# A change to a kernel

A Trainium2 kernel in Tile. Each change is traced through the code before it is run; then its result is given, and at the end why.

## The inputs

From the reference program:

~~~python
D_MODEL = 1024
BATCH = 1
SEQ = 1024
DEPTH = 1
DEC_BATCH = 1
DEC_SEQ = 32
PAST_LEN = 512
CHUNK = 64
N_META = 16
Q_BLOCK = 128
N_GROUPS = 4
GROUP_W = D_MODEL // N_GROUPS
HEAD_DIM = 64
N_HEADS = GROUP_W // HEAD_DIM
LRU_BLOCKS = 4
LRU_BW = GROUP_W // LRU_BLOCKS
LRU_C = 8.0
CONV_W = 4
D_FF = 2816
FFN_CONV = 3
ALPHA = (2.0 * DEPTH) ** 0.25
BETA_INIT = (8.0 * DEPTH) ** -0.25
LN_EPS = 1e-5
RMS_EPS = 1e-6
IN_SPLITS = (GROUP_W, GROUP_W,
             GROUP_W, GROUP_W, GROUP_W, N_HEADS,
             GROUP_W, GROUP_W, GROUP_W,
             GROUP_W, GROUP_W, GROUP_W, N_HEADS, N_HEADS, GROUP_W)
D_IN = 12 * GROUP_W + 3 * N_HEADS
STATE_NAMES = ('lru_conv', 'lru_h', 'fox_k', 'fox_v', 'fox_logf', 'sb_k', 'sb_v', 'dn_conv', 'dn_S', 'ffn_conv')
kernel_name = 'hybrid_streaming_encoder_step'
_first_inputs = setup_inputs
_narrow_inputs = setup_inputs
~~~

The reference program's inputs, by name, type and shape:

~~~text
x_prompt: float32 [1, 1024, 1024]
x_sample: float32 [1, 32, 1024]
state_lru_conv: float32 [1, 1, 3, 256]
state_lru_h: float32 [1, 1, 256]
cache_fox_k: float32 [1, 1, 512, 4, 64]
cache_fox_v: float32 [1, 1, 512, 4, 64]
cache_fox_logf: float32 [1, 1, 512, 4]
cache_sb_k: float32 [1, 1, 512, 4, 64]
cache_sb_v: float32 [1, 1, 512, 4, 64]
state_dn_conv: float32 [1, 1, 3, 768]
state_dn_S: float32 [1, 1, 4, 64, 64]
state_ffn_conv: float32 [1, 1, 2, 2816]
meta_tokens: float32 [16, 1024]
ln_in_g: float32 [1024]
ln_in_b: float32 [1024]
w_in: float32 [1, 1024, 3084]
b_in: float32 [1, 3084]
lru_conv_w: float32 [1, 4, 256]
lru_conv_b: float32 [1, 256]
lru_w_a: float32 [1, 4, 64, 64]
lru_b_a: float32 [1, 256]
lru_w_x: float32 [1, 4, 64, 64]
lru_b_x: float32 [1, 256]
lru_lambda: float32 [1, 256]
dn_conv_w: float32 [1, 4, 768]
dn_a_log: float32 [1, 4]
dn_dt_bias: float32 [1, 4]
dn_norm_g: float32 [1, 64]
grp_norm_g: float32 [1, 3, 256]
w_o: float32 [1, 1024, 1024]
ln1_g: float32 [1, 1024]
ln1_b: float32 [1, 1024]
ffn_w_in: float32 [1, 1024, 5632]
ffn_conv_w: float32 [1, 3, 2816]
ffn_conv_b: float32 [1, 2816]
ffn_w_out: float32 [1, 2816, 1024]
ln2_g: float32 [1, 1024]
ln2_b: float32 [1, 1024]
~~~

## The kernel

This version passes the check below. Parts that the changes do not touch are left out, as marked.

~~~python
import math
from itertools import chain
from contextlib import ExitStack, contextmanager
import concourse.bass as bass
import concourse.tile as tile
from concourse import mybir
F32 = mybir.dt.float32
F32R = mybir.dt.float32r
I32 = mybir.dt.int32
AF = mybir.ActivationFunctionType
OP = mybir.AluOpType
AX = mybir.AxisListType
P = 128
D = 1024
NS = 32
NM = 16
SEQ = 1024
T = NS + NM + SEQ
# ... lines 19 to 21 left out
DFF = 2816
NFT = DFF // P
ALPHA = 2.0 ** 0.25
LN_EPS = 1e-5
RMS_EPS = 1e-6
NEG = -1e30
UW = 1080
TB = [(0, 48)] + [(48 + 128 * i, 128) for i in range(8)]
CH = [(0, 304), (304, 384), (688, 384)]
CHTB = [(0, 1, 2), (3, 4, 5), (6, 7, 8)]
C_LRU_X, C_LRU_G = 0, 256
C_FQ, C_FK, C_FV, C_FF = 512, 768, 1024, 1280
C_SQ, C_SK, C_SV = 1284, 1540, 1796
C_DQ, C_DK, C_DV, C_DAB, C_DG = 2052, 2308, 2564, 2820, 2828
def AP(t, offset, ap):
    return bass.AP(tensor=t.tensor, offset=t.offset + offset, ap=ap)
class Gen:
    def __init__(self, tc, ins, outs, ctx):
        self.tc, self.nc, self.I, self.O, self.ctx = tc, tc.nc, ins, outs, ctx
        self.n = 0
        self.tab_users = []
        self.mmi, self.wide = 0, True
        tp = lambda name, bufs, **k: ctx.enter_context(tc.tile_pool(name=name, bufs=bufs, **k))
        self.cp = tp("cp", 1)
        self.wp = tp("wp", 2)
        self.tp = tp("tp", 2)
        self.hp = tp("hp", 1)
# ... lines 49 to 54 stand in the diff
        self.n += 1
        return f"{s}_{self.n}"
    def C(self, shape, name, dt=F32):
        return self.cp.tile(shape, dt, name=name, tag=name)
    def slots(self, U, E=0, X=0):
        if self.ups:
            self.ups.close()
        self.ups = ExitStack()
# ... lines 63 to 70 stand in the diff
    def X(self, *a):
        return self.U(*a, tag="X") if len(a) == 3 else self.U(a[0], F32, UW, "X")
    def S(self, shape, tag, bufs=2, dt=F32):
        return self.tp.tile(shape, dt, name=self.nm(tag), tag=tag, bufs=bufs)
    def H(self, name, w=384, dt=F32):
        return self.hp.tile([P, 384], dt, name=self.nm(name), tag="h1", bufs=NH1)[:, :w]
    def S1(self, name, n=256):
        return self.tp.tile([P, 256], F32, name=self.nm(name), tag="s1", bufs=NS1)[:, :n]
    def psum(self, single, pairs):
        if self.banks:
            self.banks.close()
        self.banks = ExitStack()
        self.pq = self.banks.enter_context(self.tc.tile_pool(name=self.nm("pq"), bufs=2, space=bass.MemoryType.PSUM,
                                                              reuse_waits="tile"))
        self.nps, self.npw = single, pairs
    def PS(self, name="ps"):
        return self.pq.tile([P, 512], F32, name=self.nm(name), tag="ps", bufs=self.nps)
    def PW(self, name="pw"):
        return self.pq.tile([P, 2, 512], F32, name=self.nm(name), tag="pw", bufs=self.npw)
    def MM(self, name="mm"):
        self.mmi = (self.mmi + 1) % 8
        if self.wide and self.mmi >= 2:
            return self.PS()
        return self.pp.tile([P, 512], F32, name=self.nm(name), tag="mm", bufs=2)
    def act(self, out, in_, f, bias=0.0, scale=1.0, **k):
        if f == AF.Copy:
            return self.nc.scalar.activation(out, in_, f, scale=scale, **k)
# ... lines 98 to 104 left out
    def first(self):
        p = self.tc.cur_priority
        self.tc.cur_priority = p - 100000
        yield
# ... lines 109 to 139 left out
    def rsqrt_s(self, out, v, tmp):
# ... lines 141 to 144 left out
        for _ in range(3):
# ... lines 146 to 149 left out
    def pack(self, rows, parts, q):
        o, pos = 0, {}
        for i, (name, off, k) in enumerate(parts):
# ... lines 153 to 157 left out
        nc, I = self.nc, self.I
# ... lines 159 to 190 left out
    def consts1(self):
# ... lines 192 to 206 left out
        for i, c in enumerate((C_FQ, C_FQ + P, C_SQ, C_SQ + P)):
            self.ts(self.bin8[:, i:i + 1], self.bin[c], 0.125, None, OP.mult)
    def consts_load(self):
        nc, I = self.nc, self.I
# ... lines 211 to 223 left out
        self.n1, _ = self.pack(self.r1, parts1, [nc.sync])
# ... lines 225 to 244 left out
    def ln_load(self, ci):
        nc, I = self.nc, self.I
        for tb in CHTB[ci]:
            t0, n = TB[tb]
            x = self.xs[tb]
            if tb == 0:
                nc.sync.dma_start(x[:NS, :], AP(I["x_sample"], 0, [[D, NS], [1, D]]))
                nc.sync.dma_start(x[NS:NS + NM, :], I["meta_tokens"])
            else:
                nc.sync.dma_start(x, AP(I["x_prompt"], (tb - 1) * P * D, [[D, P], [1, D]]))
    def ln_in(self, ci):
# ... lines 256 to 259 left out
        for i, tb in enumerate(CHTB[ci]):
# ... lines 261 to 269 left out
        for i, tb in enumerate(CHTB[ci]):
# ... lines 271 to 275 left out
    def ln_turn(self, ci):
        nc = self.nc
        c0, cw = CH[ci]
        for f in range(8):
# ... lines 280 to 287 left out
            hi, lo = self.hT[0][f][:, c0:c0 + cw], self.hT[1][f][:, c0:c0 + cw]
            nc.vector.tensor_copy(hi, hs[:, :cw])
            self.tt(lo, hs[:, :cw], hi.bitcast(F32), OP.subtract, nc.vector if f % 4 == 3 else nc.gpsimd)
    def split_w(self, src, ap, n, m, after=None):
        nc = self.nc
        w = n * m
        st = self.wp.tile([P, 512], F32, name=self.nm("wst"), tag="wst", bufs=NWS)[:, :w]
        hi = self.wp.tile([P, 512], F32R, name=self.nm("whi"), tag="whi", bufs=NWH)[:, :w]
        lo = self.wp.tile([P, 512], F32R, name=self.nm("wlo"), tag="wlo", bufs=NWH)[:, :w]
# ... lines 297 to 302 left out
    def load_w(self, src, ld, row, nk, col, after=None):
# ... lines 304 to 311 left out
    def load_rows(self, src, row, nk, c0, w, ld=D):
# ... lines 313 to 317 left out
            for i in range(n):
                H.append(hi[:, w * i:w * i + w])
                L.append(lo[:, w * i:w * i + w])
        return H, L
    def proj_units(self, c, evac):
        wh, wl = self.load_w(self.I["w_in"], 3084, 0, 8, c)
        for ci, (c0, cw) in enumerate(CH):
            ps = self.MM()
            yield from self.dense_units(ps, wh, wl, self.hT[0], self.hT[1], c0, cw)
            evac(ps, ci, c0, cw)
    def dense_units(self, ps, whi, wlo, xh, xl, c0, cw):
        n = len(xh)
        for k in range(n):
            self.mm(ps[:, :cw], whi[k], xh[k][:, c0:c0 + cw], k == 0, False)
            self.mm(ps[:, :cw], whi[k], xl[k][:, c0:c0 + cw], False, False)
            self.mm(ps[:, :cw], wlo[k], xh[k][:, c0:c0 + cw], False, k == n - 1)
            if k % 2:
                yield
    def dense_chunk(self, *a):
        for _ in self.dense_units(*a):
            pass
    def proj(self, *a):
        for _ in self.proj_units(*a):
            pass
    def proj_t(self, key):
        for _ in self.proj_t_units(key):
            pass
# ... lines 345 to 354 stand in the diff
        w = sum(x[1] for x in pieces)
        if key == "g":
            hi, lo = [], []
            for half in range(2):
                h = self.U("wvh", F32R, 4 * w).rearrange("p (k m) -> p k m", k=4)
                l = self.U("wvl", F32R, 4 * w).rearrange("p (k m) -> p k m", k=4)
                for k in range(4):
                    st = self.wp.tile([P, 512], F32, name=self.nm("wst"), tag="wst", bufs=NWS)[:, :w]
                    o = 0
                    for c, m in pieces:
                        nc.sync.dma_start(st[:, o:o + m], AP(I["w_in"], (half * 512 + k * P) * 3084 + c, [[3084, P], [1, m]]))
                        o += m
                    self.act(h[:, k], st, AF.Copy)
                    self.tt(l[:, k], st, h[:, k].bitcast(F32), OP.subtract, nc.gpsimd)
                    hi.append(h[:, k])
                    lo.append(l[:, k])
        else:
            hi, lo = self.load_rows(I["w_in"], 0, 8, pieces[0][0], w, 3084)
        dr = self.dp.tile([9, P, 256], F32, name="vd" + key, tag="vd" + key)
        self.vd[key] = dr
        nx = w - 256
        if nx:
            ex = self.ex = self.C([P, 9, nx], "ex")
            nc.vector.memset(ex, 0.0)
        bias = self.H("bias_v", w)
        o = 0
        for c, k in pieces:
            nc.scalar.dma_start(bias[:, o:o + k], AP(I["b_in"], c, [[0, P], [1, k]]))
            o += k
        for tb, (t0, n) in enumerate(TB):
            ps = self.MM()
            for k in range(8):
                xh, xl = self.hT[0][k][:, t0:t0 + n], self.hT[1][k][:, t0:t0 + n]
                wh, wl = hi[k], lo[k]
                self.mm(ps[:n, :w], xh, wh, k == 0, False)
                self.mm(ps[:n, :w], xl, wh, False, False)
                self.mm(ps[:n, :w], xh, wl, False, k == 7)
                if k % 3 == 2:
                    yield
# ... lines 394 to 465 left out
    def lru_blocks(self):
# ... lines 467 to 470 left out
        for f in range(2):
            for i, nme in enumerate(("lru_w_a", "lru_w_x")):
# ... lines 473 to 482 left out
    def lru_begin(self):
        self.lru_w_in = []
        self.lru_xp = [self.U("lx") for _ in range(2)]
# ... lines 486 to 489 left out
    def lru_x(self, ci):
        c0, cw = CH[ci]
        for f, xp in enumerate(self.lru_xp):
            ps = self.MM()
            self.dense_chunk(ps, *self.lru_w_in[f], *self.hT, c0, cw)
            self.order(self.evac_pad(xp, 3, ps, ci, c0, cw, self.bin[P * f]), self.ln_act)
    def lru(self):
# ... lines 497 to 499 left out
        self.lru_g = [self.U("lg", F32, T) for _ in range(2)]
# ... lines 501 to 530 left out
    def lru_scan(self):
# ... lines 532 to 538 left out
        for f, (xa, ti, tau, a) in enumerate(st):
# ... lines 540 to 550 left out
    def lru_out(self):
        nc = self.nc
        hs, oa = self.lru_hs, self.lru_g
        for g, h in zip(oa, hs):
            self.tt(g[:, 0:NS], g[:, 0:NS], h[:, 0:NS], OP.mult)
            self.tt(g[:, NS:], g[:, NS:], h[:, NS + 3:T + 3], OP.mult)
            self.act(h[:, :T], g, AF.Square)
        ps = self.PS()
        for tb, (t0, n) in enumerate(TB):
# ... lines 560 to 583 left out
        x, e, g, eg, el, hb, be, hb2 = (t[:, i] for i in range(8))
# ... lines 585 to 642 left out
    def dn_blocks(self, name, shape, width, dt=F32):
        per = 1024 // width
        pat = "p (b %s) -> p b %s" % ((" ".join("xyz"[:len(shape)]),) * 2)
        kw = dict(zip("xyz", shape))
# ... lines 647 to 689 left out
    def dn_blockwise(self, ys):
        self.dm, self.fT = {}, {}
        self.dn_decay(0, 0)
        for t in range(10):
            if t:
                self.dn_turn(t - 1)
                self.fill(1)
# ... lines 697 to 700 left out
            self.fill(1)
    def dn_decay(self, tb, _):
# ... lines 703 to 707 left out
    def dn_pre(self, tb, ys):
# ... lines 709 to 735 left out
        kp, qp = h4(pa[0][:n, 256:512]), h4(pa[0][:n, 0:256])
        ri = self.dn_ri
        for i, (src, f) in enumerate(((kp, ri[:n, tb, 2]), (qp, ri[:n, tb, 0]), (qp, ri[:n, tb, 3]))):
            self.tt(w[:, i], src, bc(f), OP.mult)
        self.tt(self.KT[tb][:n], kp, bc(ri[:n, tb, 1]), OP.mult)
# ... lines 741 to 745 left out
    def dn_turn(self, tb):
# ... lines 747 to 750 left out
        for i, a in enumerate((w[:, 0], w[:, 1], self.KT[tb][:n].rearrange("p h d -> p (h d)"), w[:, 2])):
# ... lines 752 to 799 left out
    def dn_wu(self, tb, e, r64):
# ... lines 801 to 807 left out
        for i, x in enumerate((ke, vb)):
# ... lines 809 to 812 left out
        self.fill(1)
# ... lines 814 to 824 left out
        self.fill(1)
        at = self.AT[tb]
        bs = wb.rearrange("p (c q) d -> p c q d", c=2)
        pw = [self.PS(), self.PS()]
        for c, (c0, cn) in enumerate(self.dn_chunks(tb)):
            r = slice(c0, c0 + cn)
            for i, x in enumerate((wb, vb)):
# ... lines 832 to 840 left out
        self.fill(1)
# ... lines 842 to 857 left out
    def dn_solve(self):
# ... lines 859 to 867 left out
        for i in range(2):
# ... lines 869 to 879 left out
            for c in range(2):
# ... lines 881 to 885 left out
                self.fill(1)
# ... lines 887 to 893 left out
    def dn_chain(self):
        nc, I = self.nc, self.I
# ... lines 896 to 903 left out
        for tb, (t0, n) in enumerate(TB):
            po = self.PS()
            vb = self.VB[tb]
            for ic, (c0, cn) in enumerate(self.dn_chunks(tb)):
# ... lines 908 to 925 left out
                self.fill(1)
                if S is not None:
# ... lines 928 to 932 left out
                    self.fill(1)
# ... lines 934 to 952 left out
        on = self.S1("on")[:n]
# ... lines 954 to 971 left out
    def qk_units(self, key):
        nc, O = self.nc, self.O
        cq, ck = (C_FQ, C_FK) if key == "f" else (C_SQ, C_SK)
        oname = "fox_k" if key == "f" else "sb_k"
        small = self.qS[key] = self.C([P, 2, 2, 32], "smq" + key)
        for pr in range(2):
            for isk in range(2):
                dr = self.dp.tile([2, P, T], F32R, name=f"scr{key}{pr}{isk}", tag=f"scr{key}{pr}{isk}")
                self.qk[key, pr, isk] = dr
                c = (ck if isk else cq) + P * pr
                o8 = (0 if key == "f" else 2) + pr
                bias = self.bin[c] if isk else self.bin8[:, o8:o8 + 1]
                def ev(ps, ci, c0, cw):
                    x = self.H("qx", 384)
                    hi = self.H("qhi", 384, F32R)
                    lo = self.H("qlo", 384, F32R)
                    self.act(x[:, :cw], ps[:, :cw], AF.Identity, bias=bias, scale=1.0 if isk else 0.125)
                    nc.vector.tensor_copy(hi[:, :cw], x[:, :cw])
                    self.tt(lo[:, :cw], x[:, :cw], hi[:, :cw].bitcast(F32), OP.subtract, nc.gpsimd)
                    for i, t in ((0, hi), (1, lo)):
                        nc.sync.dma_start(dr[i, :, c0:c0 + cw].bitcast(F32), t[:, :cw].bitcast(F32))
                    if ci == 0:
                        self.ts(small[:, isk, pr, :], x[:, 0:32], 1.0, None, OP.mult, eng=nc.gpsimd)
                    if not isk:
                        return
                    po = self.MM()
                    ks = self.H("ks", 384).rearrange("p (b d) -> p b d", b=3)
                    o = 0
                    tbs = CHTB[ci]
                    for i, tb in enumerate(tbs):
                        n = TB[tb][1]
                        self.tr(po[:n, P * i:P * i + P], x[:, o:o + n])
                        o += n
                    i0 = 0
                    if ci == 0:
                        nc.scalar.copy(ks[:48, 0, :], po[:48, 0:P])
                        i0 = 1
                        nc.scalar.dma_start(AP(O["s_" + oname], P * pr, [[256, NS], [1, P]]), ks[:NS, 0, :])
                        nc.scalar.dma_start(AP(O["p_" + oname], P * pr, [[256, NM], [1, P]]), ks[NS:48, 0, :])
                    nc.scalar.copy(ks[:, i0:, :], po[:, P * i0:3 * P].rearrange("p (b d) -> p b d", d=P))
                    r0 = NM + P * (tbs[i0] - 1)
                    nc.scalar.dma_start(AP(O["p_" + oname], r0 * 256 + P * pr, [[256, P], [P * 256, 3 - i0], [1, P]]),
                                        ks[:, i0:, :])
                yield from self.proj_units(c, ev)
    def fox_logf(self):
        nc, I, O = self.nc, self.I, self.O
# ... lines 1018 to 1024 left out
        self.ts(t, f, -1.0, 0.0, OP.mult, OP.max)
        self.tt(nl, t, e, OP.add)
        lf = self.S([P, 9, 4], "flt", 2)
        self.ts(lf, nl, -1.0, None, OP.mult)
        nc.sync.dma_start(O["s_fox_logf"].rearrange("a b l h -> (a b l) h"), lf[0:NS, 0, :])
        pl = O["p_fox_logf"].rearrange("a b l h -> (a b l) h")
        nc.sync.dma_start(pl[0:NM], lf[NS:48, 0, :])
        nc.sync.dma_start(pl[NM:].rearrange("(b p) h -> p b h", p=P), lf[:, 1:9, :])
        one = lambda w: self.ones[:4, 0:1].to_broadcast([4, w])
        nf = self.U("nf")
        ps0 = self.PS()
        self.tr(ps0[:4, 0:48], nl[0:48, 0, :])
        nc.vector.tensor_tensor_scan(nf[:4, 32:48], one(16), ps0[:4, 32:48], 0.0, OP.mult, OP.add)
        prev = nf[:4, 47:48]
        sm = self.S([4, 32], "fsm", 1)
        nc.vector.tensor_copy(sm, ps0[:4, 0:32])
        for g in range(2):
            ps = self.PS()
            for b in range(4):
                self.tr(ps[:4, P * b:P * b + P], nl[:, 1 + 4 * g + b, :])
            o = 48 + 512 * g
            nc.vector.tensor_tensor_scan(nf[:4, o:o + 512], one(512), ps[:4, :], prev, OP.mult, OP.add)
            prev = nf[:4, o + 511:o + 512]
        self.nfd = self.dp.tile([4, T], F32, name="nfd", tag="nfd")
        nc.sync.dma_start(self.nfd[:, 32:T], nf[:4, 32:T])
        pf = self.S([P, 4, 4], "pf", 1)
        nc.sync.dma_start(pf, I["cache_fox_logf"].rearrange("a b (n p) h -> p (a b n) h", p=P))
# ... lines 1052 to 1058 stand in the diff
        self.selh = self.C([4, P], "selh")
        nc.gpsimd.memset(self.selh, 1.0)
        nc.gpsimd.affine_select(self.selh, self.selh, pattern=[[1, P]], base=0, channel_multiplier=-32,
                                compare_op=OP.is_ge, fill=0.0)
        nc.gpsimd.affine_select(self.selh, self.selh, pattern=[[-1, P]], base=31, channel_multiplier=32,
                                compare_op=OP.is_ge, fill=0.0)
    def attn_consts(self):
        nc = self.nc
        jq = self.C([P, 32], "jq", I32)
        for h in range(4):
            nc.gpsimd.iota(jq[32 * h:32 * h + 32, :], pattern=[[1, 32]], base=0, channel_multiplier=-1)
        self.msk = {}
        for key, op in (("f", OP.is_gt), ("s", OP.is_ge)):
            m = self.C([P, 32], "msk" + key)
            self.ts(m, jq, 0.0, NEG, op, OP.mult)
            self.msk[key] = m
# ... lines 1075 to 1083 stand in the diff
        dr = self.vd[key].rearrange("b p (h d) -> p b h d", h=4)
        nc.scalar.dma_start(vs[:, :, 0:64], dr[:32, 0])
        nc.scalar.dma_start(vm[:, :, 0:64], dr[32:48, 0])
        for i in range(2):
            for b in range(4):
                nc.scalar.dma_start(vt[i][:, b, :, 0:64], dr[:, 1 + 4 * i + b])
        return vs, vm, vt, v0[:48, 520:776]
    def stacked(self, key, h):
# ... lines 1092 to 1100 stand in the diff
            o = slice(64 * half, 64 * half + 64)
            nc.sync.dma_start(b(q[o, 32:T]), b(dq[half, r, 32:T]))
            nc.sync.dma_start(b(kh[o, 32:T]), b(dk[0, r, 32:T]))
            nc.sync.dma_start(b(kl[o, 32:T]), b(dk[1, r, 32:T]))
        return q, kh, kl
    def attn_chunks(self, j):
        runs = [(0, j)] if j < 8 else [(0, 1), (2, 8)]
        return [(a, b, 32 if a == 0 else 48 + P * (a - 1), 48 + P * b) for a, b in runs]
    def scores(self, st, key, n, j, b, k0, k1):
        q, kh, kl = st
        z = self.PW().rearrange("p b c -> p (b c)")
        q0 = 32 if j == 0 else TB[j][0]
        w = k1 - k0
        m = self.mneg_r if key == "f" else self.mnegs_r
        for s in range(0, w, 512):
            e = min(s + 512, w)
            d0, d1 = max(s, q0 - k0), min(e, q0 - k0 + n)
            diag = b == j and d0 < d1
            self.mm(z[:n, s:e], q[:, q0:q0 + n], kh[:, k0 + s:k0 + e], True, False)
            self.mm(z[:n, s:e], q[:, q0:q0 + n], kl[:, k0 + s:k0 + e], False, not diag)
            if diag:
                self.mm(z[:n, d0:d1], self.identr[:n, :n], m[:n, d0 - (q0 - k0):d1 - (q0 - k0)], False, True)
        return z[:n, :w]
    def attn_row(self, key, h, j, blocks, n, V, ot):
        nc = self.nc
        vw = 65 if key == "f" else 64
        vs, vm, vt, _ = V
        x = self.PS()
        o = x[32:48, 256:256 + vw] if j == 0 else x[:, 256:256 + vw]
# ... lines 1130 to 1133 left out
        for a in range(1, j + 1, 4):
            g = min(4, j + 1 - a)
            ps = self.MM()
            for i in range(g):
                self.tr(ps[:, P * i:P * i + P], blocks[a + i])
            dst, src = pt[:, a - 1:a - 1 + g, :], ps[:, :P * g].rearrange("p (g n) -> p g n", n=P)
            if key == "f" and a == 1:
                self.act(dst, src, AF.Copy)
            else:
                nc.vector.tensor_copy(dst, src)
        self.mm(o, t0[:, :n], vm[:, h, :], True, j == 0)
        for kb in range(1, j + 1):
            self.mm(o, pt[:, kb - 1, :], vt[(kb - 1) // 4][:, (kb - 1) % 4, h, :], False, kb == j)
        dst = ot[j][32:48 if j == 0 else P, 64 * h:64 * h + 64] if j == 0 else ot[j][:, 64 * h:64 * h + 64]
        if key == "f":
            rc = self.S([P, 1], "rc", 2)
            rc = rc[32:48] if j == 0 else rc
            nc.vector.reciprocal(rc, o[:, 64:65])
            self.ts(dst, o[:, 0:64], rc, None, OP.mult)
        else:
            nc.vector.tensor_copy(dst, o)
    def stack(self, key, h):
        nf = None
        if key == "f":
            nf = self.E("nfb", F32, T)
            self.nc.scalar.dma_start(nf[:, 32:T], AP(self.nfd, h * T + 32, [[0, P], [1, T - 32]]))
# ... lines 1160 to 1167 stand in the diff
        heads = [i for i, (_, _, j, c) in enumerate(runs) if j == ROWS[0]]
# ... lines 1169 to 1175 stand in the diff
        for t in range(len(runs) + 7):
            if t == half - 8:
# ... lines 1178 to 1185 stand in the diff
                key, h, j, c = runs[t - s]
                d = rows.setdefault((key, h, j), {})
                if not d:
# ... lines 1189 to 1195 stand in the diff
                    self.attn_row(key, h, j, d["blocks"], d["n"], V[key], ot[key])
                    if (key, h, j) == ("s", 3, ROWS[-1]):
                        for _ in fill:
                            pass
                        fill = self.w_o_units("s", ot["s"])
                    if (key, h) == ("f", 3):
                        if j == ROWS[0]:
                            last = self.w_o_units("f", ot["f"])
                        late.append((t + 1, j))
            while late and late[0][0] <= t:
                j = late.pop(0)[1]
                i = ROWS.index(j)
                while done["s"] < i:
                    next(fill)
                next(last)
                if i > 1:
                    self.ln1_rows(ROWS[i - 2])
        for _ in last:
            pass
        for j in ROWS[-2:]:
            self.ln1_rows(j)
    def row_blocks(self, a, b, p):
        out, o = {}, 0
        for kb in range(a, b + 1):
            w = 16 if kb == 0 else P
            out[kb] = p[:, o:o + w]
            o += w
        return out
    def fox_max(self, d, a, b, k0, k1):
        nc, n, j = self.nc, d["n"], d["j"]
        if b == j:
            d["s"], d["mx"] = self.E("s", F32, T), self.S([P, 3], "mx", 4)
# ... lines 1228 to 1265 left out
    def sample_attn(self, key, vs, o0):
        nc, I = self.nc, self.I
        kn, vn = ("cache_fox_k", "cache_fox_v") if key == "f" else ("cache_sb_k", "cache_sb_v")
        vw = 65 if key == "f" else 64
        kc = self.E("kc", F32, 1024).rearrange("p (b d) -> p b d", b=4)
        nc.scalar.dma_start(kc, I[kn].rearrange("a b (n p) h d -> p (a b n) (h d)", p=P))
        vc = self.E("vc", F32, 16 * vw).rearrange("p (b h d) -> p b h d", b=4, h=4)
# ... lines 1273 to 1290 left out
        if key == "f":
            self.mm(z[:, 0:512], self.selh, self.nfs[:, 0:512], False, True)
            self.mm(z[:, 512:544], self.selh, self.nfs[:, 512:544], False, False)
# ... lines 1294 to 1309 left out
        nc.scalar.copy(pt, ps.rearrange("p (b n) -> p b n", b=4))
        x = self.PS()
        self.tr(x[:32, :P], p[:, 512:544])
        pn = self.S([32, P], "pn", 1)
        nc.vector.tensor_copy(pn, x[:32, :P])
        po = self.PS()
        for h in range(4):
            o = po[0:32, vw * h:vw * h + vw]
            for b in range(4):
                self.mm(o, pt[:, b, 32 * h:32 * h + 32], vc[:, b, h, :], b == 0, False)
            self.mm(o, pn[:, 32 * h:32 * h + 32], vs[:, h, :], False, True)
        src = po[0:32, 0:4 * vw].rearrange("p (h d) -> p h d", h=4)
        dst = o0[0:32, :].rearrange("p (h d) -> p h d", h=4)
        if key == "f":
            rc = self.S([32, 4], "rcs", 1)
            nc.vector.reciprocal(rc[:, :, None], src[:, :, 64:65])
            self.tt(dst, src[:, :, 0:64], rc[:, :, None].to_broadcast([32, 4, 64]), OP.mult)
        else:
            nc.vector.tensor_copy(dst, src)
    def residual(self):
        nc = self.nc
        self.hd = self.dp.tile([9, P, D], F32, name="hd", tag="hd")
        g, b = self.gain_tiles("ln_in", "U")
        self.ts(b, b, ALPHA, None, OP.mult)
        for tb, (t0, n) in enumerate(TB):
            x = self.xs[tb][:n]
            self.stt(x, x, ALPHA, g[:n], OP.mult, OP.mult)
# ... lines 1337 to 1343 stand in the diff
        return [load(self.I["w_o"], P * k0, 2, 512 * half, 512) for half in range(2)]
    def cat_rows(self, mixer, tb, ot=None):
        t0, n = TB[tb]
        x, hi, lo = (self.H(nme, 256, dt).rearrange("p (a t) -> p a t", a=2)[:, :, :n]
                     for nme, dt in (("cx", F32), ("chi", F32R), ("clo", F32R)))
        if ot is None:
            k0 = {"a": 0, "d": 2}[mixer]
            self.nc.sync.dma_start(x, self.catd[k0:k0 + 2, :, t0:t0 + n].rearrange("a p t -> p a t"))
        else:
            i = {"f": 1, "s": 2}[mixer]
            ps = self.PS()
            for pr in range(2):
                self.tr(ps[:, P * pr:P * pr + n], ot[tb][:n, P * pr:P * pr + P])
                self.act(x[:, pr], ps[:, P * pr:P * pr + n], AF.Copy, scale=self.grp_g[:, 2 * i + pr:2 * i + pr + 1])
        self.act(hi, x, AF.Copy)
        self.tt(lo, x, hi.bitcast(F32), OP.subtract, self.nc.gpsimd)
        return [[a[:, k] for k in range(2)] for a in (hi, lo)]
    def w_o_part(self, ps, x, w, n, k):
        a, b = x[0][k], x[1][k]
        self.mm(ps[:n], a, w[0][k], k == 0, False)
        self.mm(ps[:n], b, w[0][k], False, False)
        self.mm(ps[:n], a, w[1][k], False, k == 1)
    def w_o_product(self, x, w, n):
        ps = self.MM()
        for k in range(2):
            self.w_o_part(ps, x, w, n, k)
        return ps
    def w_o_units(self, mixer, ot):
        w = self.w_o_weights(mixer)
        i = {"a": 0, "f": 1, "s": 2}.get(mixer)
        if ot is not None:
            v, r = self.rms(i)
            tm = self.C([P, 9], f"rmst{i}")
        elif mixer == "a":
            r = self.rms_r[0]
        def load_h(tb):
            self.nc.scalar.dma_start(self.h[tb][:TB[tb][1]], self.hd[tb, :TB[tb][1]])
        def rows(tb):
            n, c = TB[tb][1], slice(tb, tb + 1)
            x = self.cat_rows(mixer, tb, ot)
            if ot is not None:
                sq = self.S1("aosq")[:n]
                self.act(sq, ot[tb][:n], AF.Square, accum_out=v[:n, c])
                self.ts(v[:n, c], v[:n, c], 1.0 / 256, RMS_EPS, OP.mult, OP.add)
# ... lines 1388 to 1393 stand in the diff
        for o, tb in enumerate(ROWS):
            if mixer == "a" and o < 7:
                load_h(ROWS[o + 2])
            n, x = TB[tb][1], nx
            if mixer == "f":
                yield
            if o < 8:
                nx = rows(ROWS[o + 1])
            for half in range(2):
                ps = self.MM()
                for k in range(2):
                    self.w_o_part(ps, x, w[half], n, k)
                    if half + k < 2 and mixer != "f":
                        yield
                self.w_o_done[mixer] = o + half
                h = self.h[tb][:n, 512 * half:512 * half + 512]
                if mixer == "d":
                    self.tt(h, h, ps[:n], OP.add)
                else:
                    self.stt(h, ps[:n], r[:n, tb:tb + 1], h, OP.mult, OP.add)
            if mixer != "f":
                yield
    def gain_tiles(self, name, tag="E"):
        out = []
        for c in "gb":
            t = self.U("gain", F32, D, tag)
            self.nc.scalar.dma_start(t, AP(self.I[f"{name}_{c}"], 0, [[0, P], [1, D]]))
            out.append(t)
        return out
    def row_scales(self, st, n, eng=None):
        mv = self.S([P, 5], "bmv", 3)
        mu, v, r, tm, b = (mv[:n, i:i + 1] for i in range(5))
        self.nc.vector.bn_aggr(mv[:n, 0:2], st)
        self.ts(v, v, LN_EPS, None, OP.add)
        self.act(tm, v, AF.Ln)
        self.act(r, tm, AF.Exp, scale=-0.5)
        self.tt(tm, r, r, OP.mult, eng)
        self.tt(tm, tm, v, OP.mult, eng)
        self.ts(tm, tm, -0.5, 1.5, OP.mult, OP.add, eng)
        self.tt(r, r, tm, OP.mult, eng)
        self.tt(b, mu, r, OP.mult, eng)
        self.ts(b, b, -1.0, None, OP.mult, eng=eng)
        return r, b
    def ln1_rows(self, tb):
        nc = self.nc
        x, n = self.h[tb], TB[tb][1]
        st = self.S([P, 2, 6], "bst", 3)
        for i in range(2):
            nc.vector.bn_stats(st[:n, i, :], x[:n, 512 * i:512 * i + 512])
        r, b = self.row_scales(st[:n], n)
# ... lines 1444 to 1450 stand in the diff
                self.ffn_first = self.ffn_gate(0)
                next(self.ffn_first)
            for f in range(8):
                ps = self.PS()
                o = 0
                for tb in CHTB[ci]:
                    n = TB[tb][1]
                    self.tr(ps[:, o:o + n], self.h[tb][:n, P * f:P * f + P])
                    o += n
                hs = self.H("hs", cw)
                self.act(hs, ps[:, :cw], AF.Identity, bias=self.ln1_c[:, 8 + f:9 + f], scale=self.ln1_c[:, f:f + 1])
                hi, lo = self.x1[0][f][:, c0:c0 + cw], self.x1[1][f][:, c0:c0 + cw]
                nc.vector.tensor_copy(hi, hs)
                r = self.tt(lo, hs, hi.bitcast(F32), OP.subtract, nc.gpsimd if f % 3 == 2 else nc.vector)
        self.ln1_last = r.ins
    def ln1_gains(self):
        gains = self.gain_tiles("ln1")
        for tb, (_, n) in enumerate(TB):
            h = self.h[tb][:n]
            self.order(self.tt(h, h, gains[0][:n], OP.mult).ins, self.ln1_last)
            self.tt(h, h, gains[1][:n], OP.add, self.nc.gpsimd if tb % 3 == 2 else None)
    def ffn_gate(self, f):
        nc = self.nc
        xp = self.X("fx")
        nc.gpsimd.tensor_copy(xp[:, 0:2], self.ffn_state[:, f:44:22])
        nc.gpsimd.memset(xp[:, 34:36], 0.0)
        whi, wlo = self.load_w(self.I["ffn_w_in"], 2 * DFF, 0, 8, P * f)
        for ci in LATE:
            if ci == LATE[-1]:
                yield
            c0, cw = CH[ci]
            ps = self.MM()
            self.dense_chunk(ps, whi, wlo, self.x1[0], self.x1[1], c0, cw)
# ... lines 1484 to 1486 left out
        yield xp
    def ffn_tile(self, f):
        nc, I = self.nc, self.I
        L = 1074
        *_, xp = self.ffn_gate(f) if f else self.ffn_first
# ... lines 1492 to 1498 left out
        whi, wlo = self.load_w(I["ffn_w_in"], 2 * DFF, 0, 8, DFF + P * f)
        hi, lo = self.E("ah", F32R, T), self.E("al", F32R, T)
        for ci in LATE:
            c0, cw = CH[ci]
            ps = self.MM()
            self.dense_chunk(ps, whi, wlo, self.x1[0], self.x1[1], c0, cw)
# ... lines 1505 to 1513 left out
    def ffn_acc(self, tb, c0, wh, wl, acts, first):
# ... lines 1515 to 1517 left out
        for k, (xh, xl) in enumerate(acts):
            a, b = xh[:, t0:t0 + n], xl[:, t0:t0 + n]
# ... lines 1520 to 1527 left out
    def ffn_out(self, f0, acts, first):
        for c0 in range(0, D, 256):
# ... lines 1530 to 1532 left out
    def rows_late(self, src, row, nk, c0, w):
# ... lines 1534 to 1536 left out
        for k in range(0, nk, g):
            st = self.wp.tile([P, 512], F32, name=self.nm("wst"), tag="wst", bufs=NWS).rearrange("p (k m) -> p k m", k=g)
            self.nc.sync.dma_start(st, AP(src, (row + P * k) * D + c0, [[D, P], [P * D, g], [1, w]]))
# ... lines 1540 to 1542 left out
    def ffn_last(self, f0, acts):
# ... lines 1544 to 1557 left out
        parts = lambda tb: [(0, D)] if tb < 8 else [(0, 512), (512, D)]
# ... lines 1559 to 1571 left out
                    self.act(y, y, AF.Identity, bias=b, scale=r)
    def ffn(self):
        f = 0
        for g, n in enumerate(FFN_GROUPS):
            acts = []
            f0 = f
            for i in range(n):
                acts.append(self.ffn_tile(f))
                if f == 0:
                    self.ln1_gains()
                f += 1
            if f < NFT:
                self.ffn_out(f0, acts, g == 0)
            else:
                self.ffn_last(f0, acts)
    def ln2(self, tb, gains, c0, c1, after):
        nc, O = self.nc, self.O
        y = self.h[tb][:TB[tb][1], c0:c1]
        g, b = (a[:TB[tb][1], c0:c1] for a in gains)
        self.order(self.tt(y, y, g, OP.mult).ins, after)
        self.tt(y, y, b, OP.add, nc.vector if c0 else nc.gpsimd)
        if tb == 0:
            nc.sync.dma_start(AP(O["y_sample"], 0, [[D, NS], [1, D]]), y[:NS])
        else:
            nc.sync.dma_start(AP(O["y_prompt"], (tb - 1) * P * D + c0, [[D, P], [1, c1 - c0]]), y)
    def build(self):
        self.catd = self.dp.tile([4, P, T], F32, name="catd", tag="catd")
# ... lines 1599 to 1605 stand in the diff
        self.ln_in(0)
        self.consts1()
        self.lru_begin()
        self.consts_load()
        self.ln_turn(0)
        self.ln_in(1)
        self.lru_x(0)
        self.ln_turn(1)
        self.ln_in(2)
        self.lru_x(1)
        self.ln_turn(2)
        self.consts2()
        self.lru_x(2)
        self.lru_params()
        self.table(T_GELU)
        self.lru()
        self.proj_t("g")
        xp = [self.dn_proj(i) for i in range(2)]
        self.table(T_SQRT)
        self.lru_scan()
        self.dn_gates()
        self.table(T_GELU)
        self.lru_out()
        y = []
        for i in range(4):
            y.append(self.dn_conv(i, xp[i]))
            xp.append(self.dn_proj(i + 2))
        ys = [y[0:2], y[2:4]]
        self.dn_norms(ys)
# ... lines 1635 to 1641 stand in the diff
        self.dn_blockwise(ys)
        self.dn_solve()
# ... lines 1644 to 1655 stand in the diff
        self.ln1()
        self.table(T_GELU)
        self.ffn()
        self.banks.close()
# ... lines 1660 to 1668 stand in the diff
          "sqrt_and_others": (AF.Sqrt,), "all": (AF.Exp, AF.Ln, AF.Tanh, AF.Gelu_apprx_tanh, AF.Sqrt)}
T_EXP, T_GELU, T_SQRT = "natural_log_exp_and_others", "gelu_apprx_tanh_and_others", "sqrt_and_others"
_INS = ['x_prompt', 'x_sample', 'state_lru_conv', 'state_lru_h', 'cache_fox_k', 'cache_fox_v', 'cache_fox_logf',
        'cache_sb_k', 'cache_sb_v', 'state_dn_conv', 'state_dn_S', 'state_ffn_conv', 'meta_tokens', 'ln_in_g', 'ln_in_b',
        'w_in', 'b_in', 'lru_conv_w', 'lru_conv_b', 'lru_w_a', 'lru_b_a', 'lru_w_x', 'lru_b_x', 'lru_lambda', 'dn_conv_w',
        'dn_a_log', 'dn_dt_bias', 'dn_norm_g', 'grp_norm_g', 'w_o', 'ln1_g', 'ln1_b', 'ffn_w_in', 'ffn_conv_w',
        'ffn_conv_b', 'ffn_w_out', 'ln2_g', 'ln2_b']
def _state(pre, L):
    return [(pre + "lru_conv", (1, 1, 3, 256)), (pre + "lru_h", (1, 1, 256)), (pre + "fox_k", (1, 1, L, 4, 64)),
            (pre + "fox_v", (1, 1, L, 4, 64)), (pre + "fox_logf", (1, 1, L, 4)), (pre + "sb_k", (1, 1, L, 4, 64)),
            (pre + "sb_v", (1, 1, L, 4, 64)), (pre + "dn_conv", (1, 1, 3, 768)), (pre + "dn_S", (1, 1, 4, 64, 64)),
            (pre + "ffn_conv", (1, 1, 2, 2816))]
_OUTS = [("y_prompt", (1, 1024, 1024)), ("y_sample", (1, 32, 1024))] + _state("p_", 1040) + _state("s_", 32)
def kernel(**inputs):
    import numpy as np
    import concourse.bacc as bacc
    from concourse.bass_utils import run_bass_kernel_spmd
    nc = bacc.Bacc("TRN2", target_bir_lowering=False, num_devices=1)
    arrays, ins, outs = {}, {}, {}
    for name in _INS:
        a = np.ascontiguousarray(inputs[name])
        arrays["in_" + name] = a
        ins[name] = nc.dram_tensor("in_" + name, a.shape, mybir.dt.from_np(a.dtype), kind="ExternalInput").ap()
    for name, shape in _OUTS:
        outs[name] = nc.dram_tensor("out_" + name, shape, F32, kind="ExternalOutput").ap()
    with tile.TileContext(nc) as tc:
        with ExitStack() as ctx:
            Gen(tc, ins, outs, ctx).build()
    r = run_bass_kernel_spmd(nc, [arrays], core_ids=[0])
    return tuple(r.results[0]["out_" + name] for name, _ in _OUTS)
~~~

## The check

Each version is built for the chip and then run in the instruction-level simulator with its race detector on. The run must end, and the outputs must be finite and agree with the reference within bounds. A version can fail by a data race, a semaphore race, a deadlock, NaN or inf, wrong values, a read of memory that it has not written, or a refusal by the build. The simulator fills memory that was never written with NaN and refuses most reads of bytes that still belong to an earlier tile. Tile gives a tile its slot at its first write; tiles of one tag take their slots in the order in which the code first writes them, while other ready work may be reordered; a deadlock over slots is found when the kernel is built. The race detector takes semaphore waits and drains, with what follows from them, as order. Queue order serves between TensorE's matmuls and transposes, except in the row-tile case below; on another engine it does not order a compute instruction's write after an earlier compute instruction's read, whatever the distance. It also counts as data races, when nothing orders them, two engines on one PSUM bank and 32-partition quadrant, reads included; two matmuls from different row tiles of one tiling mode into one bank and quadrant; and two Pool instructions in which different Q7 cores both read or both write the same 16 partitions, the cores being counted from each operand's start partition. A wait on an engine's compute instruction covers its earlier compute instructions. Most reads of SBUF or PSUM bytes last written under another tensor's name are refused, padding included.

## Change 1, to the kernel above

~~~diff
--- before.py
+++ after.py
@@ -49,6 +49,7 @@
         self.pp = tp("pp", 2, space=bass.MemoryType.PSUM)
         self.banks, self.ups = None, None
         self.psum(6, 0)
+        self.kp = tp("kp", 2)
         self.slots(NU)
         self.dp = tp("dp", 1, space=bass.MemoryType.DRAM)
     def nm(self, s):
@@ -63,8 +64,11 @@
         self.up = self.ups.enter_context(self.tc.tile_pool(name=self.nm("up"), bufs=2, reuse_waits="tile"))
         self.nu = {"U": U, "E": E, "X": X}
     def U(self, name="u", dt=F32, w=UW, tag="U"):
-        tag = tag if self.nu[tag] else "U"
-        t = self.up.tile([P, UW], dt, name=self.nm(name), tag=tag, bufs=self.nu[tag])
+        if tag == "T":
+            t = self.kp.tile([P, UW], dt, name=self.nm(name), tag=tag, bufs=NT)
+        else:
+            tag = tag if self.nu[tag] else "U"
+            t = self.up.tile([P, UW], dt, name=self.nm(name), tag=tag, bufs=self.nu[tag])
         return t if w == UW else t[:, :w]
     def E(self, *a):
         return self.U(*a, tag="E") if len(a) == 3 else self.U(a[0], F32, UW, "E")
@@ -345,10 +349,12 @@
     def fill(self, n):
         for _ in range(n):
             next(self.filler, None)
-    def fillers(self):
-        for key in "sf":
-            yield from self.qk_units(key)
-            yield from self.proj_t_units(key)
+    def done(self, key):
+        self.proj_done.add(key)
+        yield
+    def fillers(self, key):
+        yield from self.qk_units(key)
+        yield from self.proj_t_units(key)
     def proj_t_units(self, key):
         nc, I, O = self.nc, self.I, self.O
         pieces = {"s": ((C_SV, 256),), "f": ((C_FV, 256),), "g": ((C_DG, 256), (C_DAB, 8), (C_FF, 4))}[key]
@@ -1052,7 +1058,7 @@
         ps1 = self.PS()
         for b in range(4):
             self.tr(ps1[:4, P * b:P * b + P], pf[:, b, :])
-        nfs = self.nfs = self.U("nfs", F32, 1056)[:4]
+        nfs = self.nfs = self.U("nfs", F32, 1056, "T")[:4]
         self.ts(nfs[:, 544:1056], ps1[:4, :], -1.0, None, OP.mult)
         nc.vector.tensor_tensor_scan(nfs[:, 0:512], one(512), nfs[:, 544:1056], 0.0, OP.mult, OP.add)
         nc.vector.tensor_tensor_scan(nfs[:, 512:544], one(32), sm, nfs[:, 511:512], OP.mult, OP.add)
@@ -1075,9 +1081,10 @@
     def load_v(self, key):
         nc = self.nc
         vw = 65 if key == "f" else 64
-        v0 = self.U("v0", F32, 776)
+        tag = "T" if key == "f" else "U"
+        v0 = self.U("v0", F32, 776, tag)
         vs, vm = (v0[:r, 260 * i:260 * i + 260].rearrange("p (h d) -> p h d", h=4)[:, :, :vw] for i, r in ((0, 32), (1, 16)))
-        vt = [self.U("v" + key, F32, 4 * 4 * vw).rearrange("p (b h d) -> p b h d", b=4, h=4) for _ in range(2)]
+        vt = [self.U("v" + key, F32, 4 * 4 * vw, tag).rearrange("p (b h d) -> p b h d", b=4, h=4) for _ in range(2)]
         if key == "f":
             for t in (vs[:, :, 64:65], vm[:, :, 64:65], vt[0][:, :, :, 64:65], vt[1][:, :, :, 64:65]):
                 nc.gpsimd.memset(t, 1.0)
@@ -1092,9 +1099,7 @@
         nc = self.nc
         pr, h2 = divmod(h, 2)
         r = slice(64 * h2, 64 * h2 + 64)
-        q = self.U("qst", F32R, T)
-        kh = self.U("kst", F32R, T)
-        kl = self.U("klt", F32R, T)
+        q, kh, kl = (self.U(x, F32R, T, "T" if h % 2 else "U") for x in ("qst", "kst", "klt"))
         dq, dk = self.qk[key, pr, 0], self.qk[key, pr, 1]
         b = lambda a: a.bitcast(F32)
         for half in range(2):
@@ -1160,8 +1165,8 @@
         self.stacks[key, h] = self.stacked(key, h), nf
     def open_mixer(self, key):
         self.V[key] = v = self.load_v(key)
-        self.ot[key] = [v[3]] + [u[:, b] for u in (self.U("ot", F32, 1024).rearrange("p (b d) -> p b d", b=4)
-                                                   for _ in range(2)) for b in range(4)]
+        self.ot[key] = [v[3]] + [u[:, b] for u in (self.U("ot", F32, 1024, tag).rearrange("p (b d) -> p b d", b=4)
+                                                   for tag in ("U", "T" if key == "f" else "U")) for b in range(4)]
     def attention(self):
         runs = [(key, h, j, c) for key in "sf" for h in range(4) for j in ROWS for c in reversed(self.attn_chunks(j))]
         half = len(runs) // 2
@@ -1169,7 +1174,6 @@
         V, ot, st, rows = self.V, self.ot, self.stacks, {}
         stages = {"f": [self.fox_max, self.fox_exp], "s": [self.sb_log, self.sb_sum]}
         self.w_o_done = {"s": 0}
-        self.load_h()
         self.sample_attn("s", V["s"][0], ot["s"][0])
         fill = chain(self.w_o_units("a", None), self.w_o_units("d", None))
         late, done = [], self.w_o_done
@@ -1178,8 +1182,13 @@
                 self.open_mixer("f")
             if t == half + 3:
                 self.sample_attn("f", V["f"][0], ot["f"][0])
-            if t + AHEAD in heads:
-                self.stack(*runs[t + AHEAD][:2])
+            if t < heads[1]:
+                self.fill(FILL0)
+            ahead = t + (AHEAD if t > heads[1] else 1)
+            if ahead in heads:
+                if ahead == heads[1]:
+                    self.fill(1000)
+                self.stack(*runs[ahead][:2])
             for s in (0, 1, 3):
                 if not 0 <= t - s < len(runs):
                     continue
@@ -1189,7 +1198,7 @@
                     d.update(st=st[key, h][0], nf=st[key, h][1], j=j, n=16 if j == 0 else P, blocks={}, carry=0.0)
                 if s < 2:
                     stages[key][s](d, *c)
-                    for _ in range(2 * s if key == "s" else s + (t % FILL == 0) * s):
+                    for _ in range(2 * s * (t >= heads[1]) if key == "s" else s + (t % FILL == 0) * s):
                         next(fill, None)
                 elif c[0] == 0:
                     del rows[key, h, j]
@@ -1337,7 +1346,7 @@
             self.tt(x, x, b[:n], OP.add, nc.gpsimd)
             nc.sync.dma_start(self.hd[tb, :n], x)
     def load_h(self):
-        self.h = [self.U("h", F32, D) for _ in range(9)]
+        self.h = [self.U("h", F32, D, "T") for _ in range(9)]
     def w_o_weights(self, mixer):
         k0 = {"a": 0, "f": 2, "s": 4, "d": 6}[mixer]
         load = self.rows_late if mixer == "f" else self.load_rows
@@ -1388,6 +1397,8 @@
                 self.rsqrt(r[:n, c], v[:n, c], tm[:n, c])
             return x
         if mixer == "a":
+            self.fox_logf()
+            self.load_h()
             for tb in ROWS[:2]:
                 load_h(tb)
         nx = rows(ROWS[0])
@@ -1444,7 +1455,9 @@
         self.act(x[:n], x[:n], AF.Identity, bias=b, scale=r)
     def ln1(self):
         nc = self.nc
-        self.x1 = [[self.U("xh", F32R, T) for _ in range(8)], [self.U("xl", F32R, T) for _ in range(8)]]
+        pairs = [[self.U(x, F32R, T, "T" if 4 <= 2 * f + i < 11 else "U") for i, x in enumerate(("xh", "xl"))]
+                 for f in range(8)]
+        self.x1 = list(zip(*pairs))
         for ci in LATE:
             c0, cw = CH[ci]
             if ci == LATE[-1]:
@@ -1599,7 +1612,7 @@
         self.vd, self.qk, self.qS, self.rms_r = {}, {}, {}, {}
         self.st1, self.st2 = self.C([P, 52], "st1"), self.C([P, 88], "st2")
         self.xs = [self.U("x", F32, D) for _ in TB]
-        self.hT = [[self.U(x, F32R, T) for _ in range(8)] for x in ("hh", "hl")]
+        self.hT = [[self.U(x, F32R, T, "T") for _ in range(8)] for x in ("hh", "hl")]
         self.table(T_EXP)
         self.ln_load(0)
         self.consts()
@@ -1635,7 +1648,8 @@
         ys.append([self.dn_conv(i, xp[i]) for i in (4, 5)])
         self.store_states1()
         self.wide = False
-        self.filler = self.fillers()
+        self.proj_done = set()
+        self.filler = chain(self.fillers("s"), self.done("s"), self.fillers("f"))
         self.table(T_EXP)
         self.attn_consts()
         self.dn_begin()
@@ -1644,12 +1658,12 @@
         self.dn_solve0()
         self.dn_chain()
         self.psum(2, 2)
-        self.slots(25, 8, 2)
+        self.slots(9, 8, 2)
         self.V, self.ot, self.stacks = {}, {}, {}
+        while "s" not in self.proj_done:
+            self.fill(1)
         self.stack("s", 0)
         self.open_mixer("s")
-        self.fill(1000)
-        self.fox_logf()
         self.attention()
         self.wide = True
         self.psum(6, 0)
@@ -1660,9 +1674,10 @@
         self.ups.close()
 AHEAD = 5
 FILL = 4
+FILL0 = 6
 LATE = [0, 2, 1]
 ROWS = [0, 8, 1, 7, 2, 6, 3, 5, 4]
-NU, NH1, NS1, NWS, NWH = 35, 6, 3, 3, 4
+NU, NT, NH1, NS1, NWS, NWH = 19, 16, 6, 3, 3, 4
 LP = 1075
 FFN_GROUPS = [4, 2, 4, 4, 4, 4]
 TABLES = {"natural_log_exp_and_others": (AF.Exp, AF.Ln), "gelu_apprx_tanh_and_others": (AF.Tanh, AF.Gelu_apprx_tanh),
~~~

### Trace

1. Hunks in order.
- `__init__`: new SBUF pool `kp`, opened before the `up` pool.
- `U`: tag "T" goes to `kp` with `bufs=NT` (16).
- `done(key)`, and `fillers` split by key.
- `nfs` moves to T. `load_v("f")` takes v0 and two vt from T.
- `stacked` takes q, kh, kl from T for odd h. The second `ot` of "f" moves to T.
- `attention`: `load_h` moves out, `self.fill(FILL0)` is added, the lookahead is 1 up to heads[1], and the `fill` trips start at heads[1].
- `load_h`: nine h tiles in T. `w_o_units("a")` now calls `fox_logf` and `load_h`.
- `ln1`: x1 is split over U and T. hT goes to T.
- `build`: `slots(9, 8, 2)`, and a while loop until "s" is projected. NU is 19.

2. Space. Before, 35 slots of `UW`, then 25+8+2 = 35. After, 16+19 = 35, then 16+9+8+2 = 35, each 4320 bytes. The total is unchanged. `kp` closes only with `ctx`, after `self.ups.close()`, so the SBUF pools nest.

3. Phase one, U at 19. hT fills the 16 T slots at `ln_turn(0)`. Is U short of slots where hT used to be free already? Per key the fillers yield 4·3·4 = 48 times in `qk_units` and at least 18 in `proj_t_units`, so 132 or more for both. The visible dn fills are about 20 (`dn_blockwise`), 27 (`dn_wu`) and about 34 (`dn_chain`), plus a few in `dn_solve`. hT was therefore most likely live to the end of dn, and U had 19 slots there in the passing code as well. Parts of the dn allocation are left out.

4. The while loop. `chain(self.fillers("s"), self.done("s"), self.fillers("f"))`: the key is added when the chain reaches `done`, so the loop ends. Both `vd["s"]` and all `qk["s",..]` then exist, before `stack("s", 0)` and `open_mixer("s")`. hT is in `kp` and is not hit by `slots(9, 8, 2)`.

5. Indices in `attention`. Row j=0 has one chunk, j=8 two, the rest one: 10 runs a head. `heads` = 0, 10, ..., 70, with 80 runs and half = 40. t=0..9 fill 6 units each. `ahead` is 1..10, so at t=9 `ahead == 10`: `fill(1000)`, then stack(s,1). t=10 gives 11. t=11 gives 16. t=15 gives 20, stack(s,2). Then 25, 35, 45, 55 and 65 follow. Every head is stacked once, before its first run.

6. Is anything of "f" read before it exists? By `fill(1000)` at t=9 its projections are finished. `open_mixer("f")` is at t=32. `fill` is first advanced at t=10 with s=1 (2 trips), and that runs `fox_logf`, setting `nfd`, `nfs` and `selh`. The first `nfd` read is stack(f,0) at t=35, and `nfs` is read in `sample_attn("f")` at t=43. `self.h` is set in the same first trip, ahead of the local `load_h(tb)`. `self.ex` was written by `proj_t("g")`. Order holds.

7. T slots by first write. hT 16 are read last by the units drained by t=9, ahead in program of s1's three loads. At t=10: s1 3 + nfs 1 = 4; then h one by one to 13. "a" takes about 36 trips at 2 per t, so the last h load falls before t=28. s3 at t=25 reuses s1 or adds 3: at most 16. At t=32, v0 and two vt: h 9 + nfs + s3 3 + 3 = 16. The T `ot` (blocks 5..8) is not written until `attn_row(f,0,8)`. Its last chunk is run 42, so t=45. At t=45 stack(f,1) is emitted first: h 9 + v 3 + f1 3 = 15, since nfs had its last read at t=43 and s3's last score is at t=39. Then `ot` makes 16. f3 at t=65 takes f1's slots. No cycle.

8. U slots, nine. s0 3, v0, two vt, two `ot` = 8; nf comes at t=10, after s0's last scores at t=9. s2 at t=15 reuses s0. f0 at t=35 takes s2's slots: 5+3 = 8. The U `ot` of "f" is first written at t=46, after the last reads of the two vt of "s" at t=42: 7. f2 at t=55 reuses f0. It fits.

9. `ln1`: `4 <= 2f+i < 11` gives 7 T tiles, and 9 remain in U. T is 9 h + 7 = 16 and U is 9. f1 and f3 stacks, V and `ot` of both keys have had their last reads in `attention`, which drains `last`. `list(zip(*pairs))` gives x1[0] and x1[1], each eight tiles, so `len(xh)` is 8.

10. PSUM. A suspended filler holds one "mm" bank of two while `attn_row` calls `MM()`. The passing w_o units also yield with an open `ps`, and each `attn_row` MM is evacuated before the next is needed, so one free bank suffices. Can a filler and a w_o unit both hold a bank? No: `fill(1000)` at t=9 comes before the first `next(fill)` at t=10. `ev` needs `ps` and `po` together, but it has no yield between them. `fox_logf` uses PS with 2 buffers: ps0 ends with the `sm` copy, then ps twice, then ps1, and no attention step is suspended on a PS tile in the visible lines. It already ran under `psum(2, 2)`.

11. proj_t "f" holds `bias_v` and 4 whi + 4 wlo (NWH = 4) during t<10. w_o holds four H slots (chi and clo of two rows) and four whi/wlo, but only from t=10. The bodies of `sb_log` and `sb_sum` are left out. As w_o already held H slots beside them, they likely do not hold H tiles for long.

12. Engines. The moved Pool instructions (`lo` subtraction, `small`, the `selh` memset and selects) start at partition 0, so each core stays on its own 16 partitions. On `selh` consecutive Pool writes keep to core 0. DMA reads of `scr`, `vd` and `nfd` follow their writes as tracked DRAM tiles; Tile places the completion waits. `kp` lacks `reuse_waits="tile"`, as do `wp`, `tp` and `hp`, whose slots also rotate.

13. Weighing. No fault is found in the visible lines. Arithmetic is unchanged, so values should hold. The riskiest new point is the exact fit of T at t=32 and t=45. It is closed by nfs's last read at t=43 and by `ot` being first written only in `attn_row` at t=45. What remains is a slot deadlock through left-out dn or sb code. The forecast is a pass.

Verdict before the run: it passes the check (chance of passing: 82 in 100).

### Result

The version passed the check.

## Why change 1 passed

A near version deadlocked:

~~~text
DeadlockException: Deadlock detected!
Tile qst_740_5120 (needed by I-5123, InstDMACopy from kernel.py::1107) is waiting for a slot of tag 'T' of pool 'kp' (bufs=16); all of that tag's slots are held by hh_12_93, hh_13_94, hh_14_95, hh_15_96, hh_16_97, hh_17_98, hh_18_99, hh_19_100, hl_20_101, hl_21_102, hl_22_103, hl_23_104, hl_24_105, hl_25_106, hl_26_107, hl_27_108.
Tile whi_976_6333 (needed by I-6336, InstActivation from kernel.py::101) is waiting for a slot of tag 'whi' of pool 'wp' (bufs=4); all of that tag's slots are held by whi_873_5752, whi_876_5758, whi_879_5764, whi_882_5770.
[cut]
~~~

From that version to this one:

~~~diff
--- before.py
+++ after.py
@@ -1176,5 +1176,5 @@
         self.w_o_done = {"s": 0}
         self.sample_attn("s", V["s"][0], ot["s"][0])
-        fill = chain(self.filler, self.w_o_units("a", None), self.w_o_units("d", None))
+        fill = chain(self.w_o_units("a", None), self.w_o_units("d", None))
         late, done = [], self.w_o_done
         for t in range(len(runs) + 7):
@@ -1183,6 +1183,11 @@
             if t == half + 3:
                 self.sample_attn("f", V["f"][0], ot["f"][0])
-            if t + AHEAD in heads:
-                self.stack(*runs[t + AHEAD][:2])
+            if t < heads[1]:
+                self.fill(FILL0)
+            ahead = t + (AHEAD if t > heads[1] else 1)
+            if ahead in heads:
+                if ahead == heads[1]:
+                    self.fill(1000)
+                self.stack(*runs[ahead][:2])
             for s in (0, 1, 3):
                 if not 0 <= t - s < len(runs):
@@ -1194,5 +1199,5 @@
                 if s < 2:
                     stages[key][s](d, *c)
-                    for _ in range(2 * s if key == "s" else s + (t % FILL == 0) * s):
+                    for _ in range(2 * s * (t >= heads[1]) if key == "s" else s + (t % FILL == 0) * s):
                         next(fill, None)
                 elif c[0] == 0:
@@ -1670,4 +1675,5 @@
 AHEAD = 5
 FILL = 4
+FILL0 = 6
 LATE = [0, 2, 1]
 ROWS = [0, 8, 1, 7, 2, 6, 3, 5, 4]
~~~

The tightest point is the move of `hT` to tag `T`: 16 tiles fill all 16 slots, and the "f" projections still read them when attention begins. `stack("s", 1)` is the first later user of `T`. Here the `self.fill(FILL0)` trips at t=0 to 8, with `if ahead == heads[1]: self.fill(1000)` behind them, put every remaining projection ahead of the first writes of its three tiles in the code. The factor `(t >= heads[1])` holds back `w_o_units("a")`, whose `load_h` and `fox_logf` also take `T` slots.

The near version chained `self.filler` into `fill` and stacked at `t + AHEAD in heads`, so at t=5. Only about 8 units had been drawn inside attention by then (two each at t=1 to 4). The message shows `qst_740_5120` waiting while `hh_12_93` to `hl_27_108` hold all 16 slots.

The rule comes from the check: tiles of one tag are first written in code order. Scores of head 1 wait for `qst`, and their `attn_row` takes "mm" tiles coded ahead of later filler "mm" tiles, while those filler matmuls are what frees `hT`. That is the likely closing link. The `whi` line is likely a follow-on, as the message is cut. The deadlock was found while building, so no program reached a chip.

The trace in hindsight. The forecast was right. Steps 5 and 7 decided it: the projections are drained before the `stack("s", 1)` loads. Recounted: 10 runs a head, 80 runs, at least 132 yields for both keys, T at 16 at t=32 and again at t=45, and 7 + 9 tiles in `ln1`; all hold.

Step 10 is false in "`ev` needs `ps` and `po` together": `self.act` copies `ps` into `x` before `po` is first written, and the transposes read `x`. The conclusion stands. Step 7's "s1's three loads" are six DMA loads into three tiles, since `stacked` runs its three `dma_start` lines for each of two halves; its slot count of three is right.

Step 3's guess that `hT` outlives dn is borne out by the near message. Steps 7, 8 and 11 leaned on the left-out `sb_log` and `sb_sum` bodies; the pass settles step 13's doubt about a slot deadlock there.

To carry over. When long-lived tiles fill every slot of a tag and a generator emits their last reads, check that it is drained in code order before the next tile of that tag is first written, and that no other generator takes the tag earlier.
